# A change to a kernel

A Trainium2 kernel in Tile. Each change is traced through the code before it is run; then its result is given, and at the end why.

## The inputs

From the reference program:

~~~python
D_MODEL = 1024
BATCH = 1
SEQ = 1024
DEPTH = 1
ROPE_THETA = 10000.0
EPS = 1e-6
Q_BLOCK = 128
MLA_HEADS = 4
MLA_Q_RANK = 256
MLA_KV_RANK = 256
MLA_NOPE_DIM = 128
MLA_ROPE_DIM = 64
MLA_V_DIM = 128
DIFF_HEADS = 4
DIFF_QK_DIM = 64
DIFF_V_DIM = 2 * DIFF_QK_DIM
MIX_WIDTH = MLA_HEADS * MLA_V_DIM + DIFF_HEADS * DIFF_V_DIM
IN_SPLITS = (MLA_Q_RANK, MLA_KV_RANK, MLA_ROPE_DIM,
             DIFF_HEADS * 2 * DIFF_QK_DIM, DIFF_HEADS * 2 * DIFF_QK_DIM, DIFF_HEADS * DIFF_V_DIM)
IN_COLS = sum(IN_SPLITS)
N_GROUPS = 4
EXPERTS_PER_GROUP = 8
N_EXPERTS = N_GROUPS * EXPERTS_PER_GROUP
TOP_K = 2
D_EXPERT = 512
MOE_BLOCK = 128
kernel_name = 'hymba_mla_diffattn_hiermoe_encoder'
_drawn_inputs = setup_inputs
def setup_inputs(seed: int = 0) -> dict:
    key = jax.random.key(seed)
    ks = jax.random.split(key, 32)
    f32 = jnp.float32
    L, D = DEPTH, D_MODEL
    def nrm(k, shape, std):
        return jax.random.normal(k, shape, f32) * std
    def gain(k, shape):
        return 1.0 + 0.02 * jax.random.normal(k, shape, f32)
    return {
        'x': nrm(ks[0], (BATCH, SEQ, D), 1.0),
        'c': nrm(ks[1], (BATCH, D), 1.0),
        'w_ada': nrm(ks[2], (L, D, 6 * D), 0.5 * D ** -0.5),
        'b_ada': nrm(ks[3], (L, 6 * D), 0.02),
        'norm1_g': gain(ks[4], (L, D)),
        'w_in': nrm(ks[5], (L, D, IN_COLS), D ** -0.5),
        'q_a_norm_g': gain(ks[6], (L, MLA_Q_RANK)),
        'w_q_up': nrm(ks[7], (L, MLA_Q_RANK, MLA_HEADS * (MLA_NOPE_DIM + MLA_ROPE_DIM)), MLA_Q_RANK ** -0.5),
        'kv_a_norm_g': gain(ks[8], (L, MLA_KV_RANK)),
        'w_kv_up': nrm(ks[9], (L, MLA_KV_RANK, MLA_HEADS * (MLA_NOPE_DIM + MLA_V_DIM)), MLA_KV_RANK ** -0.5),
        'lambda_q1': nrm(ks[10], (L, DIFF_QK_DIM), 0.1),
        'lambda_k1': nrm(ks[11], (L, DIFF_QK_DIM), 0.1),
        'lambda_q2': nrm(ks[12], (L, DIFF_QK_DIM), 0.1),
        'lambda_k2': nrm(ks[13], (L, DIFF_QK_DIM), 0.1),
        'subln_g': gain(ks[14], (L, DIFF_V_DIM)),
        'w_out': nrm(ks[15], (L, MIX_WIDTH, D), MIX_WIDTH ** -0.5),
        'norm2_g': gain(ks[16], (L, D)),
        'w_router_group': nrm(ks[17], (L, D, N_GROUPS), D ** -0.5),
        'b_router_group': nrm(ks[18], (L, N_GROUPS), 0.01),
        'w_router_expert': nrm(ks[19], (L, D, N_EXPERTS), D ** -0.5),
        'b_router_expert': nrm(ks[20], (L, N_EXPERTS), 0.01),
        'w_expert_gate': nrm(ks[21], (L, N_EXPERTS, D, D_EXPERT), D ** -0.5),
        'w_expert_up': nrm(ks[22], (L, N_EXPERTS, D, D_EXPERT), D ** -0.5),
        'w_expert_down': nrm(ks[23], (L, N_EXPERTS, D_EXPERT, D), D_EXPERT ** -0.5),
        'final_norm_g': gain(ks[24], (D,)),
    }
def setup_inputs(seed=0):
    import zlib
    import numpy as np
    out = dict(_drawn_inputs(seed))
    spreads = {}
    factors = {'b_ada': 2.739,
     'norm1_g': 8.0,
     'q_a_norm_g': 8.0,
     'w_q_up': 3.156,
     'kv_a_norm_g': 8.0,
     'lambda_q1': 8.0,
     'lambda_k1': 3.045,
     'lambda_q2': 190.736,
     'lambda_k2': 3.296,
     'subln_g': 8.0,
     'norm2_g': 4.854,
     'b_router_group': 8.0,
     'b_router_expert': 8.0,
     'final_norm_g': 24.636}
    for name, (base, spread) in spreads.items():
        noise = np.random.default_rng([zlib.crc32(name.encode()), seed]).standard_normal(out[name].shape)
        drawn = base * np.exp(spread * noise) if base else spread * noise
        out[name] = __import__('jax').numpy.asarray(drawn.astype(out[name].dtype))
    for name, factor in factors.items():
        out[name] = (out[name] * factor).astype(out[name].dtype)
    return out
~~~

## The kernel

This version passes the check below. Parts that the changes do not touch are left out, as marked.

~~~python
import math
from contextlib import ExitStack
import concourse.bass as bass
import concourse.tile as tile
from concourse import mybir
from concourse.masks import make_identity
from concourse._compat import with_exitstack
F32 = mybir.dt.float32
F32R = mybir.dt.float32r
BF16 = mybir.dt.bfloat16
I32 = mybir.dt.int32
AF = mybir.ActivationFunctionType
ALU = mybir.AluOpType
AX = mybir.AxisListType
PSUM = bass.MemoryType.PSUM
DRAM = bass.MemoryType.DRAM
EPS = 1e-6
D = 1024
S = 1024
NT = 8
NE = 32
DE = 512
C = 96
# ... lines 24 to 29 stand in the diff
T0, T1, T2, T3, TN = 0, 0, 1, 2, 3
SP0, SP1, GU0, NW, NX0 = 2, 3, 13, 14, 4
NX = 2
WL, K0, KS = 7, 80, 4
LAM0 = 0.8 - 0.6 * math.exp(0.0)
@with_exitstack
def tile_hymba(
    ctx, tc, x, c, w_ada, b_ada, norm1_g, w_in, q_a_norm_g, w_q_up, kv_a_norm_g, w_kv_up,
    lambda_q1, lambda_k1, lambda_q2, lambda_k2, subln_g, w_out, norm2_g,
    w_router_group, b_router_group, w_router_expert, b_router_expert,
    w_expert_gate, w_expert_up, w_expert_down, final_norm_g, cos_t, sin_t, out, dbg=None, stop=9,
):
    nc = tc.nc
    V, A, G, T, Y = nc.vector, nc.scalar, nc.gpsimd, nc.tensor, nc.sync
    dbg = dbg or {}
    def f32(ap):
        return ap.bitcast(F32)
    def bcast_rows(src, n, cols):
        return bass.AP(tensor=src.tensor, offset=src.offset, ap=[[0, n], [1, cols]])
    def mm3(ps, ahi, alo, bhi, blo, first, last):
        T.matmul(ps, ahi, bhi, start=first, stop=False)
        T.matmul(ps, ahi, blo, start=False, stop=False)
        T.matmul(ps, alo, bhi, start=False, stop=last)
    consts = ctx.enter_context(tc.tile_pool(name="consts", bufs=1, side="right"))
    dram = ctx.enter_context(tc.tile_pool(name="dram", bufs=1, space=DRAM))
    ident = consts.tile([128, 128], F32, name="ident")
    make_identity(nc, ident)
    ones = consts.tile([128, 128], F32, name="ones")
    V.memset(ones, 1.0)
    epsc = consts.tile([128, 1], F32, name="epsc")
    V.memset(epsc, EPS)
    colsb = consts.tile([128, 72], F32, name="colsb")
# ... lines 62 to 68 left out
    ada_d = dram.tile([1, 6 * D], F32, name="ada_d")
    qk_d = dram.tile([4, 5, 128, S], F32R, name="qk_d")
# ... lines 71 to 74 left out
    h2_d = dram.tile([S, D], F32, name="h2_d")
    x2_d = dram.tile([S, D], F32, name="x2_d")
# ... lines 77 to 81 left out
    xr = x[0].rearrange("(t p) d -> p t d", p=128)
    wi = w_in[0].rearrange("(k p) n -> p k n", p=128)
    RT = dict(reuse_waits="tile")
    cTs, hTs, s1 = ExitStack(), ExitStack(), ExitStack()
    ps1 = s1.enter_context(tc.tile_pool(name="s1ps", bufs=1, space=PSUM, **RT))
# ... lines 87 to 94 left out
    def store(dst, src):
        Y.dma_start(f32(dst), f32(src))
    def w_tiles():
        return (wp.tile([128, 4, 512], F32, name="wraw", tag="wraw", bufs=2),
                wp.tile([128, 4, 512], F32R, name="whi", tag="whi"),
                wp.tile([128, 4, 512], F32R, name="wlo", tag="wlo"))
    def split_w(tiles, src, ks, width):
        raw, hi, lo = (w[:, ks, :width] for w in tiles)
        Y.dma_start(raw, src)
        A.copy(hi, raw)
        V.tensor_sub(lo, raw, f32(hi))
    wa = w_ada[0].rearrange("(p k) n -> p k n", k=8)
    def ada_load(pool, n, bufs):
        w = pool.tile([128, 8, 256], F32, name="adaw", tag="adaw", bufs=bufs)
        Y.dma_start(w, wa[:, :, n * 256:(n + 1) * 256])
        return w
    def ada_sum(pool, w, eng, bufs=4):
        acc = pool.tile([128, 256], F32, name="adaacc", tag="adaacc", bufs=bufs)
        if eng is V:
            V.tensor_scalar(acc, w[:, 0], sc[:, 0:1], None, op0=ALU.mult)
            for k in range(1, 8):
                V.scalar_tensor_tensor(acc, w[:, k], sc[:, k:k + 1], acc, op0=ALU.mult, op1=ALU.add)
        else:
            for k in range(8):
                A.activation(w[:, k], w[:, k], AF.Copy, scale=sc[:, k:k + 1])
            G.tensor_add(w[:, 0:4], w[:, 0:4], w[:, 4:8])
            G.tensor_add(w[:, 0:2], w[:, 0:2], w[:, 2:4])
            G.tensor_add(acc, w[:, 0], w[:, 1])
        return acc
    def in_proj(t, width, w, ps, ds=range(8)):
        for d in ds:
            hi, lo = w[d // 4][1:]
# ... lines 127 to 143 stand in the diff
            V.tensor_mul(t2[:, :, h], ps[:, :, 1 - h],
                         sinb[:, t, h][:, None, :].to_broadcast([128, m, 32]))
        ov = o.rearrange("p m c (h d) -> p m c h d", h=2)
        V.tensor_add(ov[:, :, 0], t1, t2)
        A.copy(ov[:, :, 1], ov[:, :, 0])
    def flip(tiles):
        ptr = ps1.tile([128, 512], F32, name="ptr", tag="tr", bufs=2)
        for i, tl in enumerate(tiles):
            T.transpose(ptr[:, i * 128:(i + 1) * 128], tl, ident)
        return ptr
    def split_q(hi, lo, src, src_lo, hi_lo, scale):
        A.activation(hi, src, AF.Copy, scale=scale)
        V.scalar_tensor_tensor(lo, src_lo, scale, f32(hi_lo), op0=ALU.mult, op1=ALU.subtract)
    def split_v(pool, pz, dst, t):
        vs = pool.tile([128, 2, 512], F32R, name="vs", tag="vs", bufs=2)
        A.copy(vs[:, 0], pz)
        V.tensor_sub(vs[:, 1], pz, f32(vs[:, 0]))
        for l in range(2):
            Y.dma_start(f32(dst[:, :, t, l].rearrange("h p d -> p h d")),
                        f32(vs[:, l].rearrange("p (h d) -> p h d", h=4)))
    def zps():
# ... lines 165 to 170 stand in the diff
        Y.dma_start(cc, c[0].rearrange("(p k) -> p k", k=8))
        A.activation(sc, cc, AF.Silu)
        rows = sr.tile([72, 128], F32, name="rows")
        V.memset(rows, 0.0)
        Y.dma_start(rows[0:48], b_ada[0].rearrange("(k p) -> k p", p=128))
        Y.dma_start(rows[48:56], norm1_g[0].rearrange("(k p) -> k p", p=128))
        Y.dma_start(rows[56:58], q_a_norm_g[0].rearrange("(k p) -> k p", p=128))
        Y.dma_start(rows[58:60], kv_a_norm_g[0].rearrange("(k p) -> k p", p=128))
        Y.dma_start(rows[60:61], subln_g)
        pcol = mps()
        T.transpose(pcol[:, 0:72], rows, ident[:72, :72])
# ... lines 182 to 188 stand in the diff
            A.activation(hThi[:, 6:8, 512:], xt.rearrange("p (a b) -> p a b", a=2), AF.Square, accum_out=st[:, 0:1])
            A.activation(st[:, 1:2], st[:, 0:1], AF.Sqrt, bias=epsc, scale=1.0 / D)
            V.reciprocal(st[:, 2:3], st[:, 1:2])
            if on_act:
                A.activation(xt, xt, AF.Copy, scale=st[:, 2:3])
            else:
                V.tensor_scalar(xt, xt, st[:, 2:3], None, op0=ALU.mult)
        def flip_x(xs, j, half):
            hs = slice(half * 512, half * 512 + 512)
            ptr = flip([xt[:, j * 128:(j + 1) * 128] for xt in xs])
            hf = sa.tile([128, 512], F32, name="hf", tag="hf", bufs=2)
            A.activation(hThi[:, j, hs], ptr, AF.Identity, bias=b1[:, j:j + 1], scale=a1[:, j:j + 1])
            V.tensor_scalar(hf, ptr, a1[:, j:j + 1], b1[:, j:j + 1], op0=ALU.mult, op1=ALU.add)
            V.tensor_sub(hTlo[:, j, hs], hf, f32(hThi[:, j, hs]))
        wq0 = [w_tiles() for _ in range(2)]
        zs = [zps() for t in range(4)]
        adas = [ada_load(sa, 0, 3), ada_load(sa, 4, 3)]
        xs = [load_x(t) for t in range(4)]
        for xt in xs:
            norm_x(xt, False)
        xs2 = []
        t8 = sr.tile([128, 8], F32, name="t8")
        for i in range(4):
            qs = slice(2 * i, 2 * i + 2)
            if i:
                adas = [ada_load(sa, i, 3), ada_load(sa, 4 + i, 3)]
            split_w(wq0[i // 2], wi[:, 2 * i:2 * i + 2, 576:1088], slice(2 * (i % 2), 2 * (i % 2) + 2), 512)
            pab = mps()
            for s, w in enumerate(adas):
                if i == 0 and s == 0:
                    for j in range(2):
                        for k in range(8):
                            T.matmul(pab[:, j:j + 1], w[:, k, j * 128:(j + 1) * 128], sc[:, k:k + 1],
                                     start=k == 0, stop=k == 7)
                    continue
                acc = ada_sum(sa, w, V if s else G, 2)
                for j in range(2):
                    T.matmul(pab[:, 2 * s + j:2 * s + j + 1], acc[:, j * 128:(j + 1) * 128], ones[:, 0:1],
                             start=True, stop=True)
            V.tensor_add(b1[:, qs], pab[:, 0:2], colsb[:, qs])
            V.tensor_add(t8[:, qs], pab[:, 2:4], colsb[:, 8 + 2 * i:10 + 2 * i])
            V.scalar_tensor_tensor(a1[:, qs], t8[:, qs], 1.0, colsb[:, 48 + 2 * i:50 + 2 * i],
                                   op0=ALU.add, op1=ALU.mult)
            for j in range(2 * i, 2 * i + 2):
                flip_x(xs, j, 0)
            for t in range(4):
                in_proj(t, 512, wq0, zs[t], range(2 * i, 2 * i + 2))
            xs2.append(load_x(4 + i))
            norm_x(xs2[i], True)
# ... lines 238 to 245 stand in the diff
        lw = sr.tile([1, 2, 64], F32, name="lw")
        ls = sr.tile([1, 4], F32, name="ls")
        V.tensor_mul(lw, lr[:, 0::2], lr[:, 1::2])
        V.reduce_sum(ls[:, 0:2], lw, axis=AX.X)
        A.activation(ls[:, 2:4], ls[:, 0:2], AF.Exp)
        V.tensor_scalar(ls[:, 0:1], ls[:, 2:3], -1.0, -LAM0, op0=ALU.mult, op1=ALU.add)
        V.tensor_add(ls[:, 1:2], ls[:, 0:1], ls[:, 3:4])
        plam = mps()
        T.matmul(plam[:, 0:1], ones[0:1, :], ls[:, 1:2], start=True, stop=True)
        V.tensor_copy(nlam, plam[:, 0:1])
    aps = ExitStack()
    ap = aps.enter_context(tc.tile_pool(name="s1m", bufs=2, side="right", **RT))
    ada_next, ada_open = [8], []
    def ada_piece(eng):
        n = ada_next[0]
        ada_next[0] += 1
        ada_open.append((n, ada_sum(ap, ada_load(ap, n, 2), eng)))
        ada_close(2)
    ADA = ("", "G", "GVV", "GVV", "VG", "VG", "VG", "VG", "V", "", "", "")
    def ada_pieces(place):
        for e in ADA[place]:
            ada_piece(V if e == "V" else G)
    def ada_close(left):
        while len(ada_open) > left:
            n, acc = ada_open.pop(0)
            pr = mps()
            T.matmul(pr[0:1, :256], ones[:, 0:1], acc, start=True, stop=True)
            br = ap.tile([1, 256], F32, name="br", tag="br")
            cs = slice(n * 256, n * 256 + 256)
            Y.dma_start(br, b_ada[:, cs])
# ... lines 276 to 315 stand in the diff
    Y.dma_start(wr[:, :, 4:36], w_router_expert[0].rearrange("(k p) n -> p k n", p=128))
    Y.dma_start(brt[:, 0:4], b_router_group.to_broadcast([128, 4]))
    Y.dma_start(brt[:, 4:36], b_router_expert.to_broadcast([128, 32]))
    iot = consts.tile([128, 48], F32, name="iot")
    G.iota(iot[:, 0:32], pattern=[[1, 32]], base=0, channel_multiplier=0, allow_small_or_imprecise_dtypes=True)
    G.iota(iot[:, 32:36], pattern=[[-1, 4]], base=4, channel_multiplier=0, allow_small_or_imprecise_dtypes=True)
    G.iota(iot[:, 36:44], pattern=[[-1, 8]], base=8, channel_multiplier=0, allow_small_or_imprecise_dtypes=True)
    i32, d4, d8 = iot[:, 0:32], iot[:, 32:36], iot[:, 36:44]
    lowt = consts.tile([128, 128], BF16, name="lowt")
    onesb = consts.tile([128, 128], BF16, name="onesb")
    G.memset(onesb, 1.0)
    G.memset(lowt, 1.0)
    G.affine_select(lowt, lowt, pattern=[[1, 128]], compare_op=ALU.is_gt, fill=0.0, base=0, channel_multiplier=-1)
    with tc.tile_pool(name="s1c", bufs=2, **RT) as sb:
        w = in_w(1600, 512)
        for t in range(NT):
            if t == 4:
                in_w(0, 256)
            pz = zps()
            in_proj(t, 512, w, pz)
            split_v(sb, pz, vd_d, t)
            ada_pieces(4 + t)
        ada_close(0)
    aps.close()
    cTp = cTs.enter_context(tc.tile_pool(name="cT", bufs=1, side="right", **RT))
    cThi = cTp.tile([128, 4, S], F32R, name="cThi")
    cTlo = cTp.tile([128, 4, S], F32R, name="cTlo")
    def load_up(wt, n):
        raw, hi, lo = (w.rearrange("p k n -> p (k n)")[:, :2 * n].rearrange("p (k n) -> p k n", k=2) for w in w_tiles())
        Y.dma_start(raw, wt[0].rearrange("(k p) n -> p k n", p=128))
        A.copy(hi, raw)
        V.tensor_sub(lo, raw, f32(hi))
        return hi, lo
    with tc.tile_pool(name="s1d", bufs=2, **RT) as sb:
        for g in range(2):
            width = 320 if g else 256
            w = in_w(256 * g, width)
            for half in range(2):
                if half:
                    if g:
                        up_w = [load_up(w_q_up, 768), load_up(w_kv_up, 1024)]
                    else:
                        in_w(256, 320)
                cns, rps = [], []
                hs = slice(half * 512, half * 512 + 512)
                for t in range(4 * half, 4 * half + 4):
                    pz = zps()
                    in_proj(t, width, w, pz[:, :width])
                    cn = sb.tile([128, 256], F32, name="cn", tag="cn", bufs=6)
                    junk = sb.tile([128, 256], F32, name="junk2", tag="junk2", bufs=1)
                    st = sb.tile([128, 4], F32, name="st2", tag="st2", bufs=4)
                    A.activation(junk, pz[:, :256], AF.Square, accum_out=st[:, 0:1])
                    A.activation(st[:, 1:2], st[:, 0:1], AF.Sqrt, bias=epsc, scale=1.0 / 256)
                    V.reciprocal(st[:, 2:3], st[:, 1:2])
                    V.tensor_scalar(cn, pz[:, :256], st[:, 2:3], None, op0=ALU.mult)
                    cns.append(cn)
                    if g:
                        rp = sb.tile([128, 1, 2, 64], F32, name="rpk", tag="rpk", bufs=5)
                        rope(sb, pz[:, 256:320].rearrange("p (m h d) -> p m h d", m=1, h=2), 1, t, rp)
                        rps.append(rp)
                for j in range(2):
                    jj = 2 * g + j
                    ptr = flip([cn[:, j * 128:j * 128 + 128] for cn in cns])
                    gcol = colsb[:, 56 + jj:57 + jj]
                    A.activation(cThi[:, jj, hs], ptr, AF.Copy, scale=gcol)
                    V.scalar_tensor_tensor(cTlo[:, jj, hs], ptr, gcol, f32(cThi[:, jj, hs]),
                                           op0=ALU.mult, op1=ALU.subtract)
                if g:
                    ptr = flip([rp[:, 0].rearrange("p c d -> p (c d)") for rp in rps])
                    A.copy(K1pe[:, hs], ptr)
                    V.tensor_sub(KLpe[:, hs], ptr[0:64], f32(K1pe[0:64, hs]))
# ... lines 387 to 393 left out
    def load_head(kind, h, part):
        if h >= 4:
            return
        src, v = (mq_d, vm_d) if kind == "m" else (qk_d, vd_d)
# ... lines 398 to 410 left out
    with tc.tile_pool(name="s1e", bufs=2, **RT) as sb:
        load_head("d", 0, 0)
        load_head("d", 0, 1)
        heads["m", 0] = [[tile_a() for _ in range(5)], None]
        def to_m(h, i, hs):
            if h == 0:
                return heads["m", 0][0][i][:, hs], lambda: None
            st = sb.tile([128, 512], F32R, name="stg", tag="stg", bufs=6)
            return st, lambda: store(mq_d[h, i, :, hs], st)
        for h in range(4):
            for src, (whi, wlo), base in ((0, qw, h * 192), (2, kw, h * 256)):
                for half in range(2):
                    hs = slice(half * 512, half * 512 + 512)
                    pz = zps()
                    for r in range(2):
                        mm3(pz, whi[:, r, base:base + 128], wlo[:, r, base:base + 128],
                            cThi[:, src + r, hs], cTlo[:, src + r, hs], r == 0, r == 1)
                    (sh, put_h), (sl, put_l) = to_m(h, src, hs), to_m(h, src + 1, hs)
                    if src == 0:
                        split_q(sh, sl, pz, pz, sh, MSC)
                    else:
                        A.copy(sh, pz)
                        V.tensor_sub(sl, pz, f32(sh))
# ... lines 434 to 437 left out
        for half in range(2):
            hs = slice(half * 512, half * 512 + 512)
            rps = []
            for t in range(4 * half, 4 * half + 4):
                ts = slice(t * 128, t * 128 + 128)
                pz = zps()
                for r in range(2):
                    mm3(pz[:, :256], cThi[:, r, ts], cTlo[:, r, ts], qv[0][:, r], qv[1][:, r], r == 0, r == 1)
                rp = sb.tile([128, 4, 2, 64], F32, name="rpq", tag="rpq", bufs=6)
                rope(sb, pz[:, :256].rearrange("p (m h d) -> p m h d", m=4, h=2), 4, t, rp)
                rps.append(rp)
                pz = zps()
                for r in range(2):
                    mm3(pz, cThi[:, 2 + r, ts], cTlo[:, 2 + r, ts], kv[0][:, r], kv[1][:, r], r == 0, r == 1)
                split_v(sb, pz, vm_d, t)
            for h in range(4):
                ptr = flip([rp[:, h].rearrange("p c d -> p (c d)") for rp in rps])
                st, put = to_m(h, 4, hs)
                split_q(st, st[64:128], ptr, ptr[64:128], st[64:128], MSC)
# ... lines 457 to 460 left out
    if stop <= 1:
        if "qk" in dbg:
            Y.dma_start(dbg["qk"], f32(qk_d))
# ... lines 464 to 466 left out
            Y.dma_start(dbg["ada"][:, 2048:], ada_d[:, 2048:])
            Y.dma_start(dbg["k1"], f32(K1pe))
            Y.dma_start(dbg["kl"], f32(KLpe))
# ... lines 470 to 472 left out
    ps2 = s2.enter_context(tc.tile_pool(name="s2ps", bufs=2, space=PSUM, **RT))
# ... lines 474 to 480 left out
    def scores(ps, parts, n):
        ns = slice(512 * n, 512 * n + 512)
        for i, (l, r) in enumerate(parts):
            T.matmul(ps[:, ns], l, r[:, ns], start=i == 0, stop=i == len(parts) - 1)
# ... lines 485 to 490 left out
    V.tensor_scalar(subg, colsb[:, 60:61], (1.0 - LAM0) * DOWN, None, op0=ALU.mult)
    mhalf = consts.tile([128, 4], F32, name="mhalf")
    V.memset(mhalf, -0.5)
    def neg_max(ps):
        mx = sm.tile([128, 1], F32, name="mx", tag="mx", bufs=6)
        V.reduce_max(mx, ps, axis=AX.X, negate=True)
        return mx
    def expo(ps, nb, z):
        e = ep.tile([128, S], F32, name="e", tag="e")
        A.activation(e, ps, AF.Exp, bias=nb, scale=1.0, accum_out=z)
        return e
    def flip_pt(e, pt, qi, b):
        ptr = ps2.tile([128, 512], F32, name="ptr2", tag="tr")
        for i in range(4):
            T.transpose(ptr[:, i * 128:(i + 1) * 128], e[:, (4 * b + i) * 128:(4 * b + i + 1) * 128], ident)
        q = slice(qi * 128, qi * 128 + 128)
        src = ptr.rearrange("p (k q) -> p k q", k=4)
        hi, lo = pt[b]
        A.copy(hi[:, :, q], src)
        return lambda: V.tensor_sub(lo[:, :, q], src, f32(hi[:, :, q]))
    work, outs = [], []
    def pv(n):
        for _ in range(min(n, len(work))):
            f, k = work.pop(0)
            f(k)
    def queue_pv(vt, pt, done):
        box = []
        def step(k):
            if k == 0:
                box.append(ps2.tile([128, 512], F32, name="po", tag="pv"))
# ... lines 521 to 523 left out
            if k == 7:
                outs.append(done(po))
        work.extend((step, k) for k in range(8))
    def put_mix(po, h, cch):
        kept = h == KEPT and cch == 0
        o = (vp if kept else sm).tile([128, 2, 512], F32R, name="om", tag="om", bufs=2 - kept)
        if kept:
            own.append(o)
        A.copy(o[:, 0], po)
# ... lines 533 to 540 left out
    def diff_out(po, h, cch):
        yield 0
        ysb = sm.tile([128, 512], F32, name="ysb", tag="ysb", bufs=1)
        A.copy(ysb, po)
        sq = sm.tile([128, 512], F32, name="sq", tag="sq", bufs=1)
        A.activation(sq, po, AF.Square, scale=DOWN)
        V.tensor_scalar(sq, sq, 1e36, None, op0=ALU.min)
        yield 0
        pss = ps2.tile([128, 512], F32, name="pss", tag="tr")
        for i in range(4):
            T.matmul(pss[:, i:i + 1], sq[:, i * 128:(i + 1) * 128], ones[:, 0:1], start=True, stop=True)
        r = sm.tile([128, 5, 4], F32, name="r", tag="r")
        V.tensor_scalar(r[:, 0], pss[:, 0:4], 1.0 / 128, EPS * DOWN * DOWN, op0=ALU.mult, op1=ALU.add)
        V.tensor_scalar(r[:, 1], r[:, 0], 2.0 ** 41, None, op0=ALU.is_lt)
        yield 1
        G.tensor_tensor(r[:, 2], r[:, 0], mhalf, op=ALU.pow)
# ... lines 557 to 559 left out
        V.tensor_scalar(r[:, 3], r[:, 3], -0.5, 1.5, op0=ALU.mult, op1=ALU.add)
# ... lines 561 to 564 left out
        for i in range(4):
            T.transpose(prb[:, i * 128:(i + 1) * 128], r[:, 4, i:i + 1].to_broadcast([128, 128]), ident)
        A.copy(sq, prb)
        V.scalar_tensor_tensor(ysb, ysb, subg, sq, op0=ALU.mult, op1=ALU.mult)
# ... lines 569 to 571 left out
    def hook(place):
        if place == 0:
            active.extend([g, next(g)] for g in outs)
            outs.clear()
        for a in list(active):
            if a[1] == place:
                a[1] = next(a[0], None)
                if a[1] is None:
                    active.remove(a)
    pts = {}
    def pt_of(kind, u):
        if u % 4 == 0:
            pts[kind] = [[tile_b(F32R, 4, 512) for _ in range(2)] for _ in range(2)]
# ... lines 585 to 598 left out
    def load_wo(n):
        for k in range(len(wo_raw), len(wo_raw) + n):
            wo_raw.append(tile_a(F32))
            Y.dma_start(wo_raw[k], wo[:, k])
    def split_wo():
        hi, lo = (tile_b(F32R, 2, 1024) for _ in range(2))
        for i in range(2):
            raw = wo_raw[2 * len(WO) + i]
            A.copy(hi[:, i], raw)
            V.tensor_sub(lo[:, i], raw, f32(hi[:, i]))
        WO.append((hi, lo))
    em = ed = half_d = None
    for n in range(32 + OFF + 1):
        u, n = n, n - OFF
        is_m, is_d = 0 <= n < 32, u < 32
        if is_m:
            h, qt = divmod(n, 8)
            qs = slice(qt * 128, qt * 128 + 128)
# ... lines 617 to 623 left out
        if half_d:
# ... lines 625 to 627 left out
            G.tensor_scalar(e2, e2, zd[:, 3:4], 1.0, op0=ALU.mult, op1=ALU.mult)
            for b in range(2):
                bs = slice(512 * b, 512 * b + 512)
                G.tensor_add(e1[:, bs], e1[:, bs], e2[:, bs])
# ... lines 632 to 641 left out
        if em is not None:
# ... lines 643 to 646 left out
        if em is not None:
            lo()
        pv(P1)
        if is_d:
            h, qt = divmod(u, 8)
            qs = slice(qt * 128, qt * 128 + 128)
            tl = heads["d", h][0]
            zd = sm.tile([128, 4], F32, name="zd", tag="zd", bufs=6)
            ps = s_tile()
            for b in range(2):
                scores(ps, [(tl[0][:, qs], tl[2]), (tl[0][0:64, qs], tl[4][0:64])], b)
            nb = neg_max(ps)
        if is_m:
            V.reciprocal(zm[:, 1:2], zm[:, 0:1])
            G.tensor_scalar(em2, em2, zm[:, 1:2], 1.0, op0=ALU.mult, op1=ALU.mult)
        if em is not None:
# ... lines 663 to 666 left out
        if ed is not None:
            pt = pt_of("d", u - 1)
            lo = flip_pt(ed, pt, (u - 1) % 4, 0)
        if is_d:
            e1 = expo(ps, nb, zd[:, 0:1])
        if ed is not None:
            lo()
        if is_d:
            ps = s_tile()
            for b in range(2):
                scores(ps, [(tl[1][:, qs], tl[3]), (tl[1][64:128, qs], tl[4][64:128])], b)
# ... lines 678 to 682 left out
            nb = neg_max(ps)
            V.reciprocal(zd[:, 2:3], zd[:, 0:1])
            G.tensor_scalar(e1, e1, zd[:, 2:3], 1.0, op0=ALU.mult, op1=ALU.mult)
        if ed is not None:
            lo = flip_pt(ed, pt, (u - 1) % 4, 1)
        if is_d:
            half_d = (e1, expo(ps, nb, zd[:, 1:2]), zd)
        if ed is not None:
            chunk_done("d", u - 1)
        pv(2)
        if ed is not None:
# ... lines 694 to 705 left out
    mixt, pms, xt3, x2s, sts, h2s, hTs3 = ({} for _ in range(7))
    def load_x(t):
        xt3[t] = tile_a(F32)
        Y.dma_start(xt3[t], xr[:, t])
    def load_mix(t):
        mixt[t] = vp.tile([128, NT, 2, 128], F32R, name="vt", tag="vt")
        if t < 4:
            for ks in (slice(0, KEPT), slice(KEPT + 1, 8)):
# ... lines 714 to 716 left out
    def out_proj(t, ks, n):
        if (t, n) not in pms:
            pms[t, n] = pmp.tile([128, 512], F32, name="pm", tag="pm")
        ns = slice(n * 512, n * 512 + 512)
# ... lines 721 to 731 left out
    while work or outs or active:
        for place in range(3):
            hook(place)
# ... lines 735 to 739 left out
        if turn == T2:
            load_x(0)
# ... lines 742 to 761 left out
    G.iota(tok, pattern=[[128, NT]], base=-BIG, channel_multiplier=1, allow_small_or_imprecise_dtypes=True)
    halves = xbp.tile([128, 2 * NT, 2], F32, name="halves")
    G.iota(halves[:, :, 0].rearrange("p (t k) -> p t k", k=2), pattern=[[1, NT], [0, 2]], base=-64,
           channel_multiplier=0, allow_small_or_imprecise_dtypes=True)
    G.iota(halves[:, :, 1], pattern=[[0, 2 * NT]], base=0, channel_multiplier=1, allow_small_or_imprecise_dtypes=True)
    iot_s = xbp.tile([128, C], F32, name="iot_s")
    G.iota(iot_s, pattern=[[1, C]], base=0, channel_multiplier=0, allow_small_or_imprecise_dtypes=True)
    xbufs = []
    def x_buf(pool):
        xbufs.append(pool.tile([C, D], F32, name="xb%d" % len(xbufs)))
        G.memset(xbufs[-1], 0.0)
    def gather(xb, gi):
        G.indirect_dma_start(out=xb, out_offset=None, in_=h2_d,
                             in_offset=bass.IndirectOffsetOnAxis(ap=gi, axis=0),
                             bounds_check=S - 1, oob_is_err=False)
    ps3 = s3.enter_context(tc.tile_pool(name="s3ps", bufs=2, space=PSUM, **RT))
    rc = s3.enter_context(tc.tile_pool(name="rc", bufs=1, **RT))
    sp = s3.enter_context(tc.tile_pool(name="sp", bufs=1, **RT))
    def row(off, r):
        Y.dma_start(r, ada_d[:, off:off + D].to_broadcast(list(r.shape)))
        return r
    def residual(t, n):
# ... lines 784 to 786 left out
        ns = slice(n * 512, n * 512 + 512)
# ... lines 788 to 793 left out
    def norm2(t):
        st = sts[t]
        V.tensor_add(st[:, 2:3], st[:, 0:1], st[:, 1:2])
        V.tensor_scalar(st[:, 3:4], st[:, 2:3], 1.0 / D, EPS, op0=ALU.mult, op1=ALU.add)
        G.tensor_tensor(st[:, 4:5], st[:, 3:4], mhalf[:, 0:1], op=ALU.pow)
        V.tensor_scalar(st[:, 5:6], st[:, 3:4], st[:, 4:5], st[:, 4:5], op0=ALU.mult, op1=ALU.mult)
        V.tensor_scalar(st[:, 5:6], st[:, 5:6], -0.5, 1.5, op0=ALU.mult, op1=ALU.add)
        V.tensor_mul(st[:, 6:7], st[:, 5:6], st[:, 4:5])
        h2s[t] = tile_a(F32)
        for n in range(2):
            ns = slice(n * 512, n * 512 + 512)
            V.scalar_tensor_tensor(h2s[t][:, ns], x2s[t][:, ns], st[:, 6:7], G2[:, ns], op0=ALU.mult, op1=ALU.mult)
            V.tensor_add(h2s[t][:, ns], h2s[t][:, ns], B2[:, ns])
        Y.dma_start(h2_d[t * 128:(t + 1) * 128], h2s[t])
    def flip_h2(t):
        hTs3[t] = tile_a(F32).rearrange("p (k q) -> p k q", k=8)
        for b in range(2):
            ptr = ps3.tile([128, 512], F32, name="ptr3", tag="tr")
            for i in range(4):
                j = 4 * b + i
                T.transpose(ptr[:, i * 128:(i + 1) * 128], h2s[t][:, j * 128:(j + 1) * 128], ident)
            A.copy(hTs3[t][:, 4 * b:4 * b + 4], ptr.rearrange("p (k q) -> p k q", k=4))
    def logits(t):
        pl = ps3.tile([128, 512], F32, name="pl", tag="rt")
        for j in range(8):
            T.matmul(pl[:, 0:36], hTs3[t][:, j], wr[:, j], start=j == 0, stop=j == 7)
# ... lines 820 to 824 left out
        V.reduce_max(m, v, axis=AX.X)
# ... lines 826 to 829 left out
        V.reduce_max(kk, k, axis=AX.X)
        V.tensor_tensor(o, k, kk[:, :, None].to_broadcast([128, n, w]), op=ALU.is_equal)
    def choose(ts):
# ... lines 833 to 840 left out
        for k in range(2):
            o = small([NA, 8], "o%d" % k)[:, :n]
            top_hot(o, M2[:, k, ts], es, d8)
            if k == 0:
                V.scalar_tensor_tensor(es, o, -3.0e38, es, op0=ALU.mult, op1=ALU.add)
# ... lines 846 to 848 left out
    def rank(ts):
        pc = ps3.tile([128, 512], F32, name="pc", tag="rt")
        for i, t in enumerate(range(ts.start, ts.stop)):
            before = [OB[:, u] for u in range(ts.start, t)] + ([obs] if ts.start else [])
            o = pc[:, i * NE:(i + 1) * NE]
            T.matmul(o, lowt, OB[:, t], start=True, stop=not before)
            for j, b in enumerate(before):
                T.matmul(o, onesb, b, start=False, stop=j == len(before) - 1)
        if ts.start:
            for j, b in enumerate([obs] + [OB[:, u] for u in range(ts.start, ts.stop)]):
                T.matmul(pc[:, (NT - NA) * NE:(NT - NA + 1) * NE], onesb, b, start=j == 0, stop=j == NT - NA)
        return pc
    def spread(o, vals, ts, eng):
        m, n = 2 * (ts.stop - ts.start), vals.shape[2]
        oh = OH[:, ts].rearrange("p t k e -> p (t k) e")
        eng.tensor_mul(o.rearrange("p a (b c) -> p a b c", c=NE), oh[:, :, None, :].to_broadcast([128, m, n, NE]),
                       vals[:, :, :, None].to_broadcast([128, m, n, NE]))
    def place(ts, pc):
# ... lines 867 to 874 left out
    def table(ps, vals, ts):
        at, v, t0 = AT[ts.start], vals[ts.start], ts.start
        n = v.shape[2]
        for i in range(2 * (ts.stop - t0)):
            T.matmul(ps[:C, 0:n], at[:, i], v[:, i],
# ... lines 880 to 886 left out
    def weigh(ts, eng):
        n = ts.stop - ts.start
        ge, em, gs = GE[:, ts], EM[:, ts], small([NA], "gs")[:, :n]
        V.reduce_sum(gs, ge, axis=AX.X)
        V.scalar_tensor_tensor(gs, em, 1.0, gs, op0=ALU.add, op1=ALU.mult)
# ... lines 892 to 901 left out
        spread(EW[ts.start], w3, ts, eng)
    def keep_pos(ts):
# ... lines 904 to 907 left out
        V.scalar_tensor_tensor(pos[:, ts], RK[:, ts], float(NE), pos[:, ts], op0=ALU.mult, op1=ALU.add)
# ... lines 909 to 921 left out
    gate1 = row(2 * D, rc.tile([128, D], F32, name="gate1"))
    B2 = row(3 * D, rc.tile([128, D], F32, name="B2"))
    G2 = row(4 * D, rc.tile([128, D], F32, name="G2"))
    n2 = tile_a(F32)
    Y.dma_start(n2, norm2_g.to_broadcast([128, D]))
    load_x(1)
# ... lines 928 to 933 left out
    def load_w(n, eng=Y):
        while len(raws) < min(n, 6 * NE):
# ... lines 936 to 939 left out
            eng.dma_start(r, (wg, wu)[i // 2][e, :, 4 * (i % 2):4 * (i % 2) + 4] if kind == "g" else
                          wd[e, :, :, 512 * i:512 * i + 512])
    def load_free(key):
        used.add(key)
        while NW <= len(raws) < 6 * NE:
# ... lines 945 to 949 left out
    def split_e(raw, half):
        hi, lo = (tile_a().rearrange("p (k f) -> p k f", k=2) for _ in range(2))
        A.copy(hi, raw[:, 2 * half:2 * half + 2])
        V.tensor_sub(lo, raw[:, 2 * half:2 * half + 2], f32(hi))
# ... lines 954 to 956 left out
    def split_to(n):
        while len(splits) < min(n, 8 * NE):
            e, ch = divmod(len(splits), 8)
# ... lines 960 to 962 left out
            splits.append(split_e(raws[key], ch % 2))
            if ch % 2:
                load_free(key)
    tA, tB = slice(0, NA), slice(NA, NT)
    for t in range(NT + 1):
# ... lines 968 to 970 left out
        elif t < NT:
# ... lines 972 to 977 left out
        if t == NT:
            load_w(GU0)
            split_to(SP0)
            weigh(tA, G)
# ... lines 982 to 987 left out
        if t == 0:
            residual(t, 0)
            V.scalar_tensor_tensor(G2, G2, 1.0, n2, op0=ALU.add, op1=ALU.mult)
        if t == NA + 1:
            choose(tA)
            EI, EW, AT = (pair_tile(w) for w in (2 * NE, 3 * NE, C))
            spread(EI[0], halves[:, 0:2 * NA], tA, G)
            so = small([NE], "so")
            V.reduce_sum(so, OB[:, tA].rearrange("p t e -> p e t"), axis=AX.X)
            G.tensor_copy(obs, so)
            soften(tA)
        if t == NT - 1:
            place(tA, pcA)
        if t + 2 < NT:
            load_mix(t + 2)
            load_x(t + 2)
# ... lines 1004 to 1012 left out
    G.memset(xb0, 0.0)
    pid, pwt = (pmp.tile([128, 512], F32, name="pt3", tag="pm") for _ in range(2))
# ... lines 1015 to 1020 left out
    place(tB, pcB)
    table(pid, EI, tB)
    tgf = sp.tile([C, NE], F32, name="tgf", tag="tgf")
    V.tensor_scalar(tgf, pid[:C, 0:NE], 128.0, 8192.0, op0=ALU.mult, op1=ALU.add)
# ... lines 1025 to 1047 left out
    ps4 = s4.enter_context(tc.tile_pool(name="s4ps", bufs=2, space=PSUM, **RT))
    xp = s4.enter_context(tc.tile_pool(name="xp", bufs=1, **RT))
# ... lines 1050 to 1052 left out
    gate2 = row(5 * D, xp.tile([C, D], F32, name="gate2"))
# ... lines 1054 to 1060 left out
    st = xp.tile([128, NT, 4], F32, name="st5")
    tlast = xp.tile([C, 1], F32, name="tlast")
    def further_blocks():
        G.memset(blk, 0.0)
        G.iota(thr, pattern=[[C, NR - 1]], base=C, channel_multiplier=0, allow_small_or_imprecise_dtypes=True)
        G.iota(io, pattern=[[1, NBM]], base=0, channel_multiplier=0, allow_small_or_imprecise_dtypes=True)
# ... lines 1067 to 1083 left out
        V.tensor_scalar(ei[:, 1], ei[:, 1], float(C * NE), float(C * NE), op0=ALU.mult, op1=ALU.add)
# ... lines 1085 to 1091 left out
    def scatter(y, si):
        G.indirect_dma_start(out=x2_d, out_offset=bass.IndirectOffsetOnAxis(ap=si, axis=0),
                             in_=y, in_offset=None, bounds_check=S - 1, oob_is_err=False, compute_op=ALU.add)
    def flip4(src, b):
        ptr = ps4.tile([128, 512], F32, name="ptr4", tag="tr")[:, 0:4 * C]
        for i in range(4):
            j = 4 * b + i
            T.transpose(ptr[:, i * C:(i + 1) * C], src[:, j * 128:(j + 1) * 128], ident[:C, :C])
        return ptr
# ... lines 1101 to 1107 left out
    def hidden_T(hm):
        ptr = flip4(hm, 0)
        hT = mp.tile([128, 4, C], F32, name="hmT", tag="hmT")
        V.tensor_copy(hT.rearrange("p a b -> p (a b)"), ptr)
        return hT
    def down(hT, w, y, n, wcol):
        e, w = (w, raws["d", w, n]) if isinstance(w, int) else (None, w)
        pd = ps4.tile([128, 512], F32, name="pd", tag="pd")[:C]
        for k in range(4):
            T.matmul(pd, hT[:, k], w[:, k], start=k == 0, stop=k == 3)
        ns = slice(n * 512, n * 512 + 512)
        V.scalar_tensor_tensor(y[:, ns], pd, wcol, gate2[:, ns], op0=ALU.mult, op1=ALU.mult)
        load_free(("d", e, n))
    def y_tile():
        return mp.tile([C, D], F32, name="y4", tag="y4")
# ... lines 1123 to 1127 left out
    def x_T(xb):
        xT = mp.tile([128, 2, 8, C], F32R, name="xT", tag="xT")
        for b in range(2):
            ptr = flip4(xb, b)
            o = [xT[:, l, 4 * b:4 * b + 4].rearrange("p a b -> p (a b)") for l in range(2)]
            A.copy(o[0], ptr)
            V.tensor_sub(o[1], ptr, f32(o[0]))
        return xT
    def chunk(ps, xT, e, ch):
        split_to(8 * e + ch + 1 + (LEAD if e < ES else LEAD1))
        hi, lo = splits[8 * e + ch]
        for k2 in range(2):
            k = 2 * (ch % 4) + k2
            mm3(ps, xT[:, 0, k], xT[:, 1, k], hi[:, k2], lo[:, k2], k == 0, k == 7)
    for i in range(1, NX):
        x_in(i)
    load_w(NW, G)
# ... lines 1145 to 1147 left out
    for e in range(NE):
# ... lines 1149 to 1170 left out
        if e == NE - 2:
            fg = tile_a(F32)
            lastp, nums = (tile_a(d)[:C] for d in (F32R, F32))
            G.iota(nums, pattern=[[1, S]], base=0, channel_multiplier=0, allow_small_or_imprecise_dtypes=True)
# ... lines 1175 to 1179 left out
    for t in range(NT):
        if t % 2 == 0:
            pair = tile_b(F32, 2, D)
# ... lines 1183 to 1194 left out
    def add_last(t):
        for n in range(2):
            ps = half_ps(("pg", "pu")[n], 128)
# ... lines 1198 to 1203 left out
        A.activation(mos[t], xs[t], AF.Square, accum_out=st[:, t, 0:1])
# ... lines 1205 to 1230 left out
        V.tensor_scalar(blk, blk, 1.0, None, op0=ALU.add)
# ... lines 1232 to 1298 left out
~~~

## The check

Each version is built for the chip and then run in the instruction-level simulator with its race detector on. The run must end, and the outputs must be finite and agree with the reference within bounds. A version can fail by a data race, a semaphore race, a deadlock, NaN or inf, wrong values, a read of memory that it has not written, or a refusal by the build. The simulator fills memory that was never written with NaN and refuses most reads of bytes that still belong to an earlier tile. Tile gives a tile its slot at its first write; tiles of one tag take their slots in the order in which the code first writes them, while other ready work may be reordered; a deadlock over slots is found when the kernel is built.

## Change 1, to the kernel above

~~~diff
--- before.py
+++ after.py
@@ -24,6 +24,7 @@
 MSC = 192 ** -0.5
 DSC = 64 ** -0.5
 P1 = 1
+W1, W2, TQ = 2, 7, 0
 PF = 6
 ON_POOL = (0, 3)
 LAG = 2
@@ -127,17 +128,14 @@
             mm3(ps, hThi[:, d, t * 128:(t + 1) * 128], hTlo[:, d, t * 128:(t + 1) * 128],
                 hi[:, d % 4, :width], lo[:, d % 4, :width], d == 0, d == 7)
     w_ahead = {}
-    def in_w(col, width):
-        if col in w_ahead:
-            return w_ahead[col]
-        w = [w_tiles() for _ in range(2)]
-        for j in range(2):
+    def in_w(col, width, parts=2):
+        w = w_ahead.setdefault(col, [])
+        for j in range(len(w), parts):
+            w.append(w_tiles())
             split_w(w[j], wi[:, 4 * j:4 * j + 4, col:col + width], slice(0, 4), width)
-        w_ahead[col] = w
         return w
-    def rope(pool, ps, m, t, o):
-        t1 = pool.tile([128, m, 2, 32], F32, name="rt1", tag="rt1")
-        t2 = pool.tile([128, m, 2, 32], F32, name="rt2", tag="rt2")
+    def rope(pool, ps, m, t, o, tmp=None):
+        t1, t2 = tmp or [pool.tile([128, m, 2, 32], F32, name=n, tag=n) for n in ("rt1", "rt2")]
         cb = cosb[:, t][:, None, None, :].to_broadcast([128, m, 2, 32])
         V.tensor_mul(t1, ps, cb)
         for h in range(2):
@@ -165,6 +163,11 @@
         return ps1.tile([128, 512], F32, name="pz", tag="z", bufs=4)
     def mps():
         return ps1.tile([128, 512], F32, name="pmi", tag="mi", bufs=2)
+    def turn_q(rps, h, i, st, hs):
+        ptr = flip([rp[:, 2 * h + i].rearrange("p c d -> p (c d)") for rp in rps])
+        r = slice(64, 128) if i == 0 else slice(0, 64)
+        split_q(st, st[r], ptr, ptr[r], st[r], DSC)
+        store(qk_d[h, i, :, hs], st)
     sc = consts.tile([128, 8], F32, name="sc")
     with tc.tile_pool(name="s1a", bufs=2, **RT) as sa, tc.tile_pool(name="s1r", bufs=1, **RT) as sr:
         cc = sr.tile([128, 8], F32, name="cc")
@@ -182,7 +185,8 @@
         V.tensor_copy(colsb, pcol[:, 0:72])
         def load_x(t):
             xt = sa.tile([128, D], F32, name="xt", tag="xt", bufs=8)
-            Y.dma_start(xt, xr[:, t])
+            if t is not None:
+                Y.dma_start(xt, xr[:, t])
             return xt
         def norm_x(xt, on_act):
             st = sa.tile([128, 4], F32, name="st", tag="st", bufs=4)
@@ -238,8 +242,41 @@
         Y.dma_start(cosb, cos_t.rearrange("(t p) d -> p t d", p=128))
         Y.dma_start(sinb[:, :, 1], sin_t.rearrange("(t p) d -> p t d", p=128))
         V.tensor_scalar(sinb[:, :, 0], sinb[:, :, 1], -1.0, None, op0=ALU.mult)
-        for j in range(8):
-            flip_x(xs2, j, 1)
+        def adaw():
+            return sa.tile([128, 8, 256], F32, name="adaw", tag="adaw", bufs=3)
+        def rope_q(pz, t, rp):
+            tmp = adaw()
+            rope(None, pz.rearrange("p (m h d) -> p m h d", m=8, h=2), 8, t, rp,
+                 [tmp[:, 2 * k:2 * k + 2].rearrange("p a (b c d) -> p (a b) c d", c=2, d=32) for k in range(2)])
+        def turn_half(rps, h, hs):
+            stg = sa.tile([128, 2, 512], F32R, name="xt", tag="xt", bufs=8)
+            for c in range(2):
+                turn_q(rps, h, c, stg[:, c], hs)
+        rps, at, zs2 = [], [0] * 4, []
+        for i in range(4):
+            rps.append(load_x(None).rearrange("p (m c d) -> p m c d", m=8, c=2))
+            rope_q(zs[i], i, rps[i])
+            zs[i] = None
+            for j in range(2 * i, 2 * i + 2):
+                flip_x(xs2, j, 1)
+            if i == 2:
+                in_w(1088, 512, 1)
+            zs2.append(zps())
+            if i == 3:
+                in_proj(7, 512, wq0, zs2[3], range(4))
+                at[3] = 4
+                in_w(1088, 512)
+            for k in range(i + 1):
+                in_proj(4 + k, 512, wq0, zs2[k], range(at[k], 2 * i + 2))
+                at[k] = 2 * i + 2
+                if i == 3:
+                    if k % 2 == 0:
+                        pair = adaw().rearrange("p (n a) (b c d) -> p n (a b) c d", n=2, c=2, d=64)
+                    rps.append(pair[:, k % 2])
+                    rope_q(zs2[k], 4 + k, rps[4 + k])
+                    turn_half(rps[0:4], k, slice(0, 512))
+        for h in range(4):
+            turn_half(rps[4:8], h, slice(512, 1024))
         lr = sr.tile([1, 4, 64], F32, name="lr")
         for i, l in enumerate((lambda_q1, lambda_k1, lambda_q2, lambda_k2)):
             Y.dma_start(lr[:, i], l)
@@ -276,40 +313,29 @@
             V.tensor_add(br, pr[0:1, :256], br)
             Y.dma_start(ada_d[:, cs], br)
     with tc.tile_pool(name="s1b", bufs=2, **RT) as sb:
-        for which in range(2):
-            w = in_w(1088, 512) if which else wq0
-            for half in range(2):
-                if half:
-                    in_w(1600 if which else 1088, 512)
-                rps = []
-                hs = slice(half * 512, half * 512 + 512)
-                for t in range(4 * half, 4 * half + 4):
-                    if which == half == 0:
-                        pz = zs[t]
-                    else:
-                        pz = zps()
-                        in_proj(t, 512, w, pz)
-                    rp = sb.tile([128, 8, 2, 64], F32, name="rp", tag="rp", bufs=5)
-                    rope(sb, pz.rearrange("p (m h d) -> p m h d", m=8, h=2), 8, t, rp)
-                    rps.append(rp)
-                for h in range(4):
-                    if which:
-                        kl = sb.tile([128, 512], F32R, name="kl", tag="stg", bufs=6)
-                    for i in range(2):
-                        ptr = flip([rp[:, 2 * h + i].rearrange("p c d -> p (c d)") for rp in rps])
-                        st = sb.tile([128, 512], F32R, name="stg", tag="stg", bufs=6)
-                        if which:
-                            A.copy(st, ptr)
-                            r = slice(64 * i, 64 * i + 64)
-                            V.tensor_sub(kl[r], ptr[r], f32(st[r]))
-                            store(qk_d[h, 2 + i, :, hs], st)
-                        else:
-                            r = slice(64, 128) if i == 0 else slice(0, 64)
-                            split_q(st, st[r], ptr, ptr[r], st[r], DSC)
-                            store(qk_d[h, i, :, hs], st)
-                    if which:
-                        store(qk_d[h, 4, :, hs], kl)
-                ada_pieces(2 * which + half)
+        w = in_w(1088, 512)
+        for half in range(2):
+            if half:
+                in_w(1600, 512)
+            rps = []
+            hs = slice(half * 512, half * 512 + 512)
+            for t in range(4 * half, 4 * half + 4):
+                pz = zps()
+                in_proj(t, 512, w, pz)
+                rp = sb.tile([128, 8, 2, 64], F32, name="rp", tag="rp", bufs=5)
+                rope(sb, pz.rearrange("p (m h d) -> p m h d", m=8, h=2), 8, t, rp)
+                rps.append(rp)
+            for h in range(4):
+                kl = sb.tile([128, 512], F32R, name="kl", tag="stg", bufs=6)
+                for i in range(2):
+                    st = sb.tile([128, 512], F32R, name="stg", tag="stg", bufs=6)
+                    ptr = flip([rp[:, 2 * h + i].rearrange("p c d -> p (c d)") for rp in rps])
+                    A.copy(st, ptr)
+                    r = slice(64 * i, 64 * i + 64)
+                    V.tensor_sub(kl[r], ptr[r], f32(st[r]))
+                    store(qk_d[h, 2 + i, :, hs], st)
+                store(qk_d[h, 4, :, hs], kl)
+            ada_pieces(2 + half)
     wr = consts.tile([128, 8, 36], F32, name="wr")
     brt = consts.tile([128, 36], F32, name="brt")
     Y.dma_start(wr[:, :, 0:4], w_router_group[0].rearrange("(k p) n -> p k n", p=128))
~~~

### Trace

1. The diff, hunk by hunk.
 - Constants: `W1, W2, TQ = 2, 7, 0` added. No printed line uses them.
 - `in_w` gains `parts` and fills a list in `w_ahead` (tags wraw, whi, wlo). `rope` gains `tmp` in place of the rt1 and rt2 tiles.
 - `turn_q` added: flip, split_q and a store to `qk_d[h, 0..1]`.
 - `load_x(None)` gives an xt tile without a DMA.
 - The s1a tail: the eight `flip_x(xs2, j, 1)` calls become a loop that ropes, projects and turns Q, using tags adaw (3), xt (8), z (4) and tr (2).
 - s1b: the `which` loop goes and only the K half remains. `ada_pieces(2 * which + half)` becomes `ada_pieces(2 + half)`.

2. `in_w`. `w_ahead.setdefault(col, [])` with `for j in range(len(w), parts)`: at i=2 `in_w(1088, 512, 1)` makes part 0; at i=3 `in_w(1088, 512)` makes part 1; in s1b `range(2, 2)` is empty and both parts return. Columns 1600, 0 and 256 start from an empty list and make both parts. Every part that is read has been split.

3. Does an early part of column 1088 take a slot that wq0 still needs? The bufs of whi and wlo depend on the unprinted line for `wp`. Taking the tightest case of two: part 0 needs the release of `wq0[0]`, whose last readers are `in_proj(6, ..., range(0, 6))` at i=2 and `in_proj(7, 512, wq0, zs2[3], range(4))` at i=3. Those need hT chunks 0 to 5 and z slots, which come from `rope_q(zs[2], ...)` and `rope_q(zs[3], ...)`. None of them needs column 1088, so there is no cycle. Part 1 needs `wq0[1]`, last read by the `in_proj(4 + k, ...)` calls at i=3; these need hT chunks up to 7 and again nothing of part 1. The copy can be held while other ready work goes ahead.

4. PSUM tag z. The four `zs` fill four banks. At i=0, `rope_q(zs[0], ...)` is the last reader of zs[0] and zs2[0] follows into the freed slot; at i=3, zs2[3] follows zs[3]. Partial sums of zs2[0] run over d 0-1, 2-3, 4-5, 6-7; zs2[3] over 0-3 and then 4-7. Does interleaving break accumulation? Each tile has its own bank. The Trainium skill (PSUM page) says that `first_mm` clears the bits of its own bank's quadrants only, and start is set at d==0 alone, so each sum survives.

5. hT reads. At i, chunks 2i and 2i+1 of the second half are written by `flip_x(xs2, j, 1)` before `in_proj(4 + k, ..., range(at[k], 2 * i + 2))`. At i=1, k=1 reads 0-3, all written. The Square scratch in `hThi[:, 6:8, 512:]` is overwritten by flips at i=3 before d=6 and 7 are read. This is ordered by tile dependencies.

6. Tag xt, eight slots. xs takes four and xs2 four. The `rps` tiles at i=0..3 follow the release of xs, whose last reads were the first-half flips. The first four `stg` tiles come at i=3 after the last xs2 flip; the last four come after `turn_half(rps[0:4], 3, ...)`, the last read of rps 0..3. Sizes: `[128, 1024]` F32 and `[128, 2, 512]` F32R are both 4096 bytes. `rps` is wholly written: c=0 by the vector add, c=1 by `A.copy`.

7. Tag adaw, three slots of 8 KiB. First writes run tmp0..tmp3, then tmp4, pair0, tmp5, tmp6, pair1, tmp7, since `rope` writes t1 before its output. At pair1 the live tiles are pair0, tmp6 and pair1: three. tmp7 follows the release of tmp6. Both pairs stay live to the last `turn_half` loop, which needs no adaw slot. It closes without a deadlock.

8. Shapes. `tmp[:, 2 * k:2 * k + 2]` is [128,2,256]; with c=2, d=32, b=4, it gives [128,8,2,32], matching m=8. The pair view has n=2, a=4, b=2, so `pair[:, k % 2]` is [128,8,2,64]. Strides merge: a steps 256 elements, which is 4 blocks of 64, or 2 of 128. `turn_q` on `stg[:, c]` works on [128,512]; `st[r]` and `ptr[r]` share partitions. The operands stay on engines that may read PSUM: A and V.

9. The K loop in s1b. kl rows 0-63 come from i=0 and 64-127 from i=1 before its store. The stg tag has six slots and needs at most three per head. Q is stored to indices 0 and 1 for both halves of S: `slice(0, 512)` from rps 0..3, `slice(512, 1024)` from rps 4..7. All of `qk_d` is written.

10. The removed block also carried calls to `ada_pieces`. Before, `ada_pieces(2 * which + half)` ran places 0, 1, 2, 3, and s1c runs `ada_pieces(4 + t)` for places 4..11. `ADA = ("", "G", "GVV", "GVV", "VG", "VG", "VG", "VG", "V", "", "", "")` holds 0+1+3+3+2+2+2+2+1 = 16 pieces. `ada_next[0]` starts at 8, so n ran 8..23; with 256 columns each this is 2048..6143, all of ada_d from 2*D on.

11. Now only places 2 and 3 run in s1b. Does another line run place 1? `ada_pieces` is defined after the s1a block, and the new s1b prints one call, `ada_pieces(2 + half)`. The only other call is in s1c with 4 to 11, and `aps.close()` follows it. The ADA line lies outside all hunks and is unchanged. So 15 pieces run: first n=8 (place 2), last n=8+15-1=22 at place 8.

12. `ada_close` writes `ada_d[:, cs]` with `cs = slice(n * 256, n * 256 + 256)`. For n=22 it ends at column 5888; columns 5888..6143 get no write. Do the s1a pieces cover them? Those are n 0..7 and go into `pab`, then a1 and b1, not into ada_d. The final `ada_close(0)` only drains opened pieces.

13. The reader: `gate2 = row(5 * D, ...)` runs `Y.dma_start(r, ada_d[:, off:off + D]...)` with off=5120, so columns 5120..6143. Its last 256 columns come from DRAM never written, which the simulator holds as NaN. `down` then multiplies by `gate2[:, ns]`; for n=1 this covers columns 512..1023, so y columns 768..1023 would be NaN and scatter into x2_d. gate1 (2048..3071), B2 and G2 end by 5119 and are intact.

14. Weighing. Slots, banks and shapes of the moved Q work close. The missing ada piece n=23 is certain on every schedule: gate2 reads 256 columns that nobody wrote. The forecast is a failure at that read of unwritten memory, with NaN in the outputs as its consequence if the read itself is let through.

Verdict before the run: it reads memory that it has not written, or goes out of bounds (chance of passing: 3 in 100).

### Result

The version produced NaN or inf.

~~~text
NonfiniteError: ada_d_78 has 24576 nan elements, 25%
~~~

## Trying a fix

Steps 11 to 13 found it: place 1 of `ADA` is no longer run, so n=23 never reaches `ada_d`. The message fits `gate2`: 96 rows of 1024 columns, of which 96 x 256 = 24576 elements, 25%, are NaN.

~~~diff
--- before.py
+++ after.py
@@ -314,4 +314,5 @@
             Y.dma_start(ada_d[:, cs], br)
     with tc.tile_pool(name="s1b", bufs=2, **RT) as sb:
+        ada_pieces(1)
         w = in_w(1088, 512)
         for half in range(2):
~~~

The added call brings back the sixteenth piece, so n runs 8 to 23 and columns 2048 to 6143 of `ada_d` are all written. It keeps the old order of pieces, with at most three accumulators open in four slots, and no new tile tag. The remaining risk is a wrong value in the moved Q work, which the NaN could have hidden; its shapes, banks and slots recount cleanly, so a pass is likely. Chance of passing: 92 in 100.

The patched version passed the check.

The run confirms that the missing place was the fault and that `ada_pieces(1)` cures it; the patched version was not run on a chip. The call supplies the missing writer, quiets no check and keeps the moved Q work, so no part of the change is given up. Another place to mend is the `ADA` line: moving the `"G"` of place 1 to one of the empty places 9 to 11 would also make sixteen pieces run.

## Why change 1 failed

The rule is that a version can fail by a read of memory that it has not written; it and the NaN fill both come from the stated check. Before the change, `ada_pieces(2 * which + half)` protected these lines: with both indices running over 0 and 1 it reached places 0 to 3, and s1c reached the rest, so every piece in `ADA` had a caller.

A chip would be harmed too (not run): `gate2` would take whatever those HBM bytes held, scaling the expert output's last 256 columns.

The trace in hindsight. Steps 10 to 13 decided it: they counted the pieces, found place 1 without a caller and followed it to the `gate2` read. The verdict gave the kind as a read of unwritten memory, and the check reported the same fault as NaN. Step 3 took two buffers as the tightest case for tags whose pool line is left out. Since the patched version keeps those moved Q lines, the doubts on `in_w`, adaw, xt and bank order in steps 3 to 8 did not fail there, in the simulator only.

To carry over. When a loop is split or shortened, list every side call in its body, here `ada_pieces`, and recount which of its runs and indices remain against what the later reads need.
